# A change to a kernel

A Trainium2 kernel in Tile. Each change is traced through the code before it is run; then its result is given, and at the end why.

## The inputs

From the reference program:

~~~python
D_MODEL = 1024
BATCH = 1
SEQ = 256
DEPTH = 1
N_HEADS = 8
QK_NOPE_DIM = 64
QK_ROPE_DIM = 32
V_HEAD_DIM = 64
Q_LORA_RANK = 256
KV_LORA_RANK = 256
ROPE_THETA = 10000.0
ATTN_WIDTH = N_HEADS * V_HEAD_DIM
Q_BLOCK = 128
FOURIER_GROUPS = 8
FOURIER_GROUP_DIM = 64
FOURIER_WIDTH = FOURIER_GROUPS * FOURIER_GROUP_DIM
N_BRANCHES = 2
N_EXPERT_GROUPS = 4
EXPERTS_PER_GROUP = 8
N_EXPERTS = N_EXPERT_GROUPS * EXPERTS_PER_GROUP
TOP_K_INNER = 2
D_EXPERT = 256
N_ADA = 6
EPS = 1e-6
IN_SIZES = (Q_LORA_RANK, KV_LORA_RANK, QK_ROPE_DIM, FOURIER_WIDTH, N_BRANCHES * D_MODEL)
IN_SPLITS = tuple(int(v) for v in np.cumsum(IN_SIZES)[:-1])
IN_COLS = int(sum(IN_SIZES))
DEPTH_2 = 2
GRID_W = 64
CTX_LEN = 256
HEAD_DIM = 64
NA_HEADS = D_MODEL // 2 // HEAD_DIM
NA_WIN_ROWS = 8
NA_WIN_COLS = 16
DIFF_HEAD_DIM = 64
DIFF_V_DIM = 2 * DIFF_HEAD_DIM
DIFF_HEADS = D_MODEL // 2 // DIFF_V_DIM
NA_WIDTH = NA_HEADS * HEAD_DIM
DIFF_QK_WIDTH = DIFF_HEADS * 2 * DIFF_HEAD_DIM
N_MOD = 9
def setup_inputs(seed=0):
    out = dict(first_inputs(seed))
    for name, value in second_inputs(seed + 1).items():
        if name != "x":
            out[name + "_2"] = value
    return out
def setup_inputs(seed=0):
    import zlib
    import numpy as np
    out = dict(_drawn_inputs(seed))
    spreads = {}
    factors = {'g_norm_mix': 8.0,
     'g_q_lat': 8.0,
     'g_kv_lat': 8.0,
     'b_gates': 8.0,
     'g_norm_ffn': 2.821,
     'b_router_group': 6.133,
     'b_router_expert': 8.0,
     'na_rpb_2': 6.134}
    for name, (base, spread) in spreads.items():
        noise = np.random.default_rng([zlib.crc32(name.encode()), seed]).standard_normal(out[name].shape)
        drawn = base * np.exp(spread * noise) if base else spread * noise
        out[name] = __import__('jax').numpy.asarray(drawn.astype(out[name].dtype))
    for name, factor in factors.items():
        out[name] = (out[name] * factor).astype(out[name].dtype)
    return out
~~~

## The kernel

This version passes the check below. Parts that the changes do not touch are left out, as marked.

~~~python
import math
from contextlib import ExitStack, nullcontext
import numpy as np
import concourse.bass as bass
import concourse.tile as tile
from concourse import mybir
F32 = mybir.dt.float32
F32R = mybir.dt.float32r
I32 = mybir.dt.int32
ALU = mybir.AluOpType
AF = mybir.ActivationFunctionType
AX = mybir.AxisListType
D = 1024
T = 256
KD = 8
NE = 32
CAP = 64
DFF = 2816
EPS = 1e-6
THETA = 10000.0
def shape_constants():
    f = np.float32
    c = {}
    ident = np.eye(128)
    tri = (np.arange(128)[:, None] < np.arange(128)[None, :])
    d = np.arange(64)
    ang = 2 * np.pi * np.outer(d, d) / 64
    cd = np.zeros((128, 256))
    for g in range(2):
        s = slice(64 * g, 64 * g + 64)
        cd[s, 64 * g:64 * g + 64] = np.cos(ang) / 8
        cd[s, 128 + 64 * g:192 + 64 * g] = -np.sin(ang) / 8
    inv1 = (np.float32(THETA) ** (-np.arange(0, 32, 2, dtype=np.float32) / np.float32(32))).astype(f)
    rows = np.concatenate([inv1, np.arange(32, 0, -1), np.arange(4, 0, -1), 64.0 * np.arange(32), np.arange(32),
                           256.0 * np.arange(8)])
    slot = 128.0 * np.arange(16)[None, :] + np.arange(128)[:, None]
    qc = np.arange(64)
    start = np.clip(qc - 8, 0, 48)
    out = ~((qc[None, :] >= start[:, None]) & (qc[None, :] < start[:, None] + 16))
    sel = np.zeros((128, 2, 2))
    for h in range(2):
        for r in range(2):
            sel[64 * h + r, h, r] = sel[64 * h + 32 + r, h, r] = 1
    c["K_misc"] = np.concatenate(
        [ident, tri, cd, np.broadcast_to(rows, (128, rows.size)), sel.reshape(128, 4), slot], axis=1).astype(f)
    s = np.arange(256)
    ang = 2 * np.pi * (np.outer(s, s) % 256) / 256
    c["K_cs"] = (np.concatenate([np.cos(ang), np.sin(ang)], axis=1) / 16).astype(f)
    c["K_iota"] = np.broadcast_to(np.arange(256), (128, 256)).astype(f).copy()
    c["K_colout"] = np.concatenate([out[::-1], out[::-1]], axis=0).astype(np.int32)
    c["K_flip"] = np.kron(np.eye(2), np.eye(64)[::-1]).astype(f)
    t = np.arange(256)
    inv2 = (np.float32(THETA) ** (-np.arange(16, dtype=np.float32) / np.float32(16))).astype(f)
    a2 = np.concatenate([(t // 64).astype(f)[:, None] * inv2, (t % 64).astype(f)[:, None] * inv2], axis=1)
    c["K_rope2"] = np.stack([np.cos(a2.astype(np.float64)), np.sin(a2.astype(np.float64))], axis=1).astype(f)
    return c
NROW = 16 + 32 + 4 + 32 + 32 + 8
class Pool:
    def __init__(self, p, bufs):
        self.p, self.bufs = p, bufs
    def tile(self, shape, dt, tag=None, name=None, bufs=1):
        tag = tag or name
        return self.p.tile(list(shape), dt, tag=tag, name=name or tag, bufs=self.bufs.get(tag, bufs))
class Turns:
    def __init__(self, *pools):
        self.n = {}
        self.use(*pools)
    def use(self, *pools):
        self.pools = [(p[0], p[2:]) for p in pools for _ in range(p[1])]
    def tile(self, shape, dt, tag):
        i = self.n.get(tag, 0)
        self.n[tag] = i + 1
        p, own = self.pools[i % len(self.pools)]
        return p.tile(shape, dt, tag=own[0] if own else tag)
class Joined:
    def __init__(self, *parts):
        self.parts = parts
    def __getitem__(self, idx):
        a, c = idx
        j = c.start // 256
        return self.parts[j][a, slice(c.start - 256 * j, c.stop - 256 * j)]
class Background:
    def __init__(self):
        self.q, self.done, self.frac, self.hold = [], set(), 0.0, 0
        self.ctx = nullcontext
    def add(self, name, gen):
        self.q.append((name, gen))
    def step(self, n=1.0):
        if self.hold:
            self.hold -= 1
            return
        self.frac += n
        while self.frac >= 1 and self.q:
            self.frac -= 1
            self.one()
        self.frac = min(self.frac, 1.0)
    def one(self):
        name, gen = self.q[0]
        try:
            with self.ctx():
                next(gen)
        except StopIteration:
            self.q.pop(0)
            self.done.add(name)
    def need(self, *names):
        while not all(n in self.done for n in names):
            self.one()
def body(tc, A, out, dbg=None, stop=None):
    nc = tc.nc
    V, S, P, PE = nc.vector, nc.scalar, nc.gpsimd, nc.tensor
    es = ExitStack()
    dbg = dbg or (lambda n, ap: None)
    def dbg2(n, xs_):
        for t in range(2):
            dbg(n + str(t), xs_[t])
    def pool(stack, name, bufs=None, **k):
        return Pool(stack.enter_context(tc.tile_pool(name=name, bufs=1, **k)), bufs or {})
# ... lines 118 to 126 left out
    e0 = es.enter_context(ExitStack())
    c0p = pool(e0, "c0")
    nmm = [0, 6]
    def pmm(shape=(128, 512), dt=F32):
        nmm[0] = (nmm[0] + 1) % nmm[1]
        return psp.tile(shape, dt, tag="mm" if nmm[0] < 4 else "fl")
    def pfl(shape=(128, 512), dt=F32):
        return psp.tile(shape, dt, tag="fl")
    def ptr(shape=(128, 512), dt=F32):
        return psp.tile(shape, dt, tag="tr")
    def half(h):
        return slice(512 * h, 512 * h + 512)
    def tok(t):
        return slice(128 * t, 128 * t + 128)
    cc = cst.tile([128, 3, 8], F32, name="cc")
    for i, n in enumerate(["c", "c_2", "c_ctx_2"]):
        src = A[n] if n == "c_ctx_2" else A[n][0]
        (P if i else nc.sync).dma_start(cc[:, i, :], src.rearrange("(p j) -> p j", j=8))
    cact = cst.tile([128, 3, 8], F32, name="cact")
    for i in range(3):
        S.activation(cact[:, i, :], cc[:, i, :], AF.Silu)
    cs1 = c0p.tile([128, 8, 32], F32, name="cs1")
    cs2 = c0p.tile([128, 8, 32], F32, name="cs2")
    for t_, cols in ((cs1, [0]), (cs2, [1, 2])):
        V.memset(t_, 0.0)
        for i, ci in enumerate(cols):
            V.tensor_copy(t_[:, :, i], cact[:, ci, :])
    ident = cst.tile([128, 128], F32, name="ident")
    S.dma_start(ident, A["K_misc"][:, 0:128])
    misc = c0p.tile([128, 384 + NROW + 4], F32, name="misc")
    S.dma_start(misc, A["K_misc"][:, 128:512 + NROW + 4])
    tri, cdm = misc[:, 0:128], misc[:, 128:384]
    o = 384
    def nextcols(n):
        nonlocal o
        o += n
        return misc[:, o - n:o]
    inv1, desc32, desc4, base64, iota32, off256 = (nextcols(n) for n in (16, 32, 4, 32, 32, 8))
    sel = nextcols(4).rearrange("p (h r) -> p h r", h=2)
    sel_r = cst.tile([128, 2, 2], F32R, name="sel_r")
    V.tensor_copy(sel_r, sel)
    iota = c0p.tile([128, 256], F32, name="iota")
    ones = c0p.tile([128, 128], F32, name="ones")
    V.memset(ones, 1.0)
    one_r = cst.tile([128, 1], F32R, name="one_r")
    V.tensor_copy(one_r, ones[:, 0:1])
    stag = c0p.tile([128, 128], F32, name="stag")
    where = {}
    small = []
    ncol = 0
    for names, ap in ((("b_sh1", "b_sc1"), A["b_ada"][0, 0:2048].rearrange("(k p) -> k p", p=128)),
                      (("g_mix",), A["g_norm_mix"][0].rearrange("(k p) -> k p", p=128)),
                      (("g_q",), A["g_q_lat"][0].rearrange("(k p) -> k p", p=128)),
                      (("g_kv",), A["g_kv_lat"][0].rearrange("(k p) -> k p", p=128)),
                      ([f"g2_{i}{j}" for i in range(2) for j in range(3)],
                       A["norm_g_2"].rearrange("i j (k p) -> (i j k) p", p=128)),
                      (("subln",), A["diff_subln_g_2"]),
                      ([f"conv{j}" for j in range(3)], A["conv_w_2"][0].rearrange("j (k p) -> (j k) p", p=128))):
        n = ap.shape[0]
        small.append((stag[ncol:ncol + n], ap))
        for i, name in enumerate(names):
            where[name] = (ncol + i * (n // len(names)), n // len(names))
        ncol += n
    colv = cst.tile([128, ncol], F32, name="colv")
    def gcol(name):
        c0, n = where[name]
        return colv[:, c0:c0 + n]
    bg, fl = Background(), Background()
    rows = {}
    def gemv_pe(w2d, c0, st):
        ps = pmm()
        wv = w2d.rearrange("(p j) n -> p j n", j=8)
        for j in range(8):
            raw = rawp.tile([128, 1024], F32, tag="raw")
            nc.sync.dma_start(raw, wv[:, j, c0:c0 + 1024])
            for h in range(2):
                g = 2 * h + j % 2
                PE.matmul(ps[32 * g:32 * g + 32, :], st[:, j, :], raw[:, half(h)], start=j < 2, stop=j > 5)
            if j % 2 and j < 7:
                yield None
        yield ps
    def section_pe(name, w2d, c0, b1d, cidx):
        n = len(cidx)
        row = drp.tile([n, 1024], F32, name=f"row_{name}")
        for i in range(n):
            rows[name, i] = row[i:i + 1]
        for pg in gemv_pe(w2d, c0, cs1 if n == 1 else cs2):
            yield
        cp = [sm.tile([128, 512], F32R, tag=tag) for tag in ("rhi", "rlo")]
        split(pg, *cp)
        br = sm.tile([2, 1024], F32, name="gvb")
        nc.sync.dma_start(br[0:n], b1d[c0:c0 + 1024].rearrange("(o n) -> o n", o=1).to_broadcast([n, 1024]))
        for h in range(2):
            ps = ptr((n, 512))
            for i, c_ in enumerate(cp):
                PE.matmul(ps, sel_r[:, h, 0:n], c_, start=i == 0, stop=i == 1)
            V.tensor_tensor(br[0:n, half(h)], br[0:n, half(h)], ps, op=ALU.add)
        P.dma_start(row, br[0:n])
    def gemv(w2d, c0, b1d, cidx, early):
        accs = []
        for _ in cidx:
            acc = accp.tile([128, 1024], F32, tag="acc")
            P.memset(acc, 0.0)
            nc.sync.dma_start(acc[0:1, :], b1d[c0:c0 + 1024].rearrange("(o n) -> o n", o=1))
            accs.append(acc)
        wv = w2d.rearrange("(p j) n -> p j n", j=8)
        for j in range(8):
            raw = (rawp if early else mrawp).tile([128, 1024], F32, tag="raw")
            nc.sync.dma_start(raw, wv[:, j, c0:c0 + 1024])
            for acc, ci in zip(accs, cidx):
                V.scalar_tensor_tensor(acc, raw, cact[:, ci, j:j + 1], acc, op0=ALU.mult, op1=ALU.add)
            yield accs
    def section(name, w2d, c0, b1d, cidx, early=False):
        for accs in gemv(w2d, c0, b1d, cidx, early):
            yield
        for i, acc in enumerate(accs):
            row = drp.tile([1, 1024], F32, name=f"row_{name}{i}")
            rows[name, i] = row
            rs = sm.tile([2, 1024], F32, name="gvb")[0:1]
            for h in range(2):
                hi = sm.tile([128, 512], F32R, tag="rhi")
                lo = sm.tile([128, 512], F32R, tag="rlo")
# ... lines 249 to 255 left out
    def want(name, *a, pe=False, **k):
        bg.add(name, (section_pe if pe else section)(name, *a, **k))
    def bcrow(name, i=0):
        t = bcp.tile([128, 1024], F32, tag="bc")
        nc.sync.dma_start(t, rows[name, i].to_broadcast([128, 1024]))
        return t
    def ab(nsh, nsc, i, g, tag):
        st = sm.tile([16, 128], F32, name="abst", bufs=2)
        nc.sync.dma_start(st[0:8], rows[nsh, i].rearrange("o (k p) -> (o k) p", p=128))
        nc.sync.dma_start(st[8:16], rows[nsc, i].rearrange("o (k p) -> (o k) p", p=128))
        ps = ptr((128, 16))
        PE.transpose(ps, st, ident[:16, :16])
        r = sm.tile([128, 2, 8], F32, name=tag, bufs=2)
        V.scalar_tensor_tensor(r[:, 0, :], ps[:, 8:16], 1.0, g, op0=ALU.add, op1=ALU.mult)
        V.tensor_copy(r[:, 1, :], ps[:, 0:8])
        return r
    def rsqrt(v, n):
        z = sm.tile([128, n], F32, name=f"rs_z{n}", bufs=3)
        w = sm.tile([128, n], F32, name=f"rs_w{n}", bufs=3)
        vs = [v]
        for i in range(2):
            q = sm.tile([128, n], F32, name=f"rs_q{i}{n}", bufs=3)
            vs.append(q)
        V.tensor_scalar(z.bitcast(I32), v.bitcast(I32), 1, None, op0=ALU.arith_shift_right)
        V.tensor_scalar(z.bitcast(I32), z.bitcast(I32), -1, 0x5f3759df, op0=ALU.mult, op1=ALU.add)
# ... lines 281 to 290 left out
    def rms(xt, perm=False):
        xh = xhp.tile([128, 1024], F32, tag="xh")
        r = rms_r(xt, xh)
        if perm:
            V.tensor_scalar(xh.rearrange("t (j p) -> t j p", j=8), xt.rearrange("t (p j) -> t j p", j=8), r, -0.125, op0=ALU.mult, op1=ALU.mult)
        else:
            for h in range(2):
                V.tensor_scalar(xh[:, half(h)], xt[:, half(h)], r, -0.125, op0=ALU.mult, op1=ALU.mult)
        return xh
    def rms_r(xt, tmp):
        ss = sm.tile([128, 2], F32, name="ss", bufs=3)
        for h in range(2):
            S.activation(tmp[:, half(h)], xt[:, half(h)], AF.Square, scale=1.0 / 32, accum_out=ss[:, h:h + 1])
        v = sm.tile([128, 1], F32, name="rs_v", bufs=3)
        V.tensor_scalar(v, ss[:, 0:1], ss[:, 1:2], EPS, op0=ALU.add, op1=ALU.add)
        return rsqrt(v, 1)
    def tr4(src, k0, nk=4, alloc=ptr):
        ps = alloc((128, nk, 128))
        for k in range(nk):
            PE.transpose(ps[:, k, :], src[:, 128 * (k0 + k):128 * (k0 + k) + 128], ident)
        return ps
    def affine(i, dst, src, a, b):
        if i % 2:
            V.tensor_scalar(dst, src, a, b, op0=ALU.mult, op1=ALU.add)
        else:
            S.activation(dst, src, AF.Identity, scale=a, bias=b)
    def split(src, hi, lo):
        S.copy(hi, src)
        return V.tensor_tensor(lo, src, hi.bitcast(F32), op=ALU.subtract)
    def xpair(w, ntok, tag="xT"):
        return [(w.tile([128, 4, ntok], F32R, tag=tag + "h"), w.tile([128, 4, ntok], F32R, tag=tag + "l")) for _ in range(2)]
    def percol(pairs):
        return [(hi[:, k, :], lo[:, k, :]) for hi, lo in pairs for k in range(4)]
    def norm_T(w, xx, mod, alloc=ptr, wu=None):
        pairs = xpair(w, 256)
        for t in range(2):
            xh = rms(xx[t])
            for b in range(2):
                ps = tr4(xh, 4 * b, alloc=alloc)
                u = (wu or w).tile([128, 4, 128], F32, tag="u", bufs=2)
                for k in range(4):
                    affine(k, u[:, k, :], ps[:, k, :], mod[:, 0, 4 * b + k:4 * b + k + 1], mod[:, 1, 4 * b + k:4 * b + k + 1])
                last = split(u, pairs[b][0][:, :, tok(t)], pairs[b][1][:, :, tok(t)])
        bg.ctx = lambda: tc.issue_after(last.ins)
        return percol(pairs)
    def wrows(w2d, k0, nk, c0, n):
        return w2d[128 * k0:128 * (k0 + nk), c0:c0 + n].rearrange("(k p) n -> p k n", p=128)
    def wtile(w, w2d, k0, nk, c0, n, rawp=rawp):
        ws = w2d if isinstance(w2d, tuple) else (w2d,)
        step = 1024 // (n * len(ws)) or 1
        res = []
        for k in range(0, nk, step):
            m = min(step, nk - k)
            raw = rawp.tile([128, m, n * len(ws)], F32, tag="raw")
            for j, src in enumerate(ws):
                nc.sync.dma_start(raw[:, :, n * j:n * j + n], wrows(src, k0 + k, m, c0, n))
            hi = w.tile([128, m, n * len(ws)], F32R, tag="whi")
            lo = w.tile([128, m, n * len(ws)], F32R, tag="wlo")
# ... lines 349 to 351 left out
    def mm3(ps, xh, xl, wh, wl, start, stop):
        PE.matmul(ps, xh, wh, start=start, stop=False)
        PE.matmul(ps, xh, wl, start=False, stop=False)
        PE.matmul(ps, xl, wh, start=False, stop=stop)
    def tick(rate):
        bg.step(rate)
        fl.step(FLD)
    def proj(w, xT, w2d, c0, n, groups, rate=0.0, pre=None, blocks=None):
        blocks = blocks or list(range(0, len(xT), 4))
        last = blocks[-1] + 3
        res = {}
        ws = {}
        for g, tts in enumerate(groups):
            for t in tts:
                res[t] = pmm((128, n))
# ... lines 367 to 378 left out
    def resid(w, xt, cs_, ps, gate, s=None, tag="pr", bufs=2):
        tm = w.tile([128, 512], F32, tag=tag, bufs=bufs)
        if s is None:
            V.tensor_tensor(tm, ps, gate[:, cs_], op=ALU.mult)
        else:
            V.scalar_tensor_tensor(tm, ps, s, gate[:, cs_], op0=ALU.mult, op1=ALU.mult)
        V.tensor_tensor(xt[:, cs_], xt[:, cs_], tm, op=ALU.add)
    w_ada, b_ada, w_fin, b_fin = A["w_ada"][0], A["b_ada"][0], A["w_ada_final"], A["b_ada_final"]
    mw, mb = A["mod_w_2"], A["mod_b_2"]
    x = [xp.tile([128, 1024], F32, tag="x") for _ in range(2)]
    ab1 = cst.tile([128, 2, 8], F32, name="ab1")
    bm = sm.tile([128, 8], F32, name="bm")
    for s_ in (1, 0):
        for ps in gemv_pe(w_ada, 1024 * s_, cs1):
            pass
        cp = sm.tile([128, 512], F32, tag=("rlo", "rhi")[s_])
        S.copy(cp, ps)
        if s_:
            for t in range(2):
                nc.sync.dma_start(x[t], A["x"][0, tok(t), :])
            for dst, src in small:
                nc.sync.dma_start(dst, src)
            ps = ptr((128, ncol))
            PE.transpose(ps, stag[:ncol, :], ident[:ncol, :ncol])
            V.tensor_copy(colv, ps)
            V.scalar_tensor_tensor(bm, gcol("b_sc1"), 1.0, gcol("g_mix"), op0=ALU.add, op1=ALU.mult)
        ps = ptr((128, 8))
        for k in range(8):
            PE.matmul(ps[:, k:k + 1], cp[:, tok(k % 4)], sel[:, k // 4, 0:1], start=True, stop=True)
        if s_:
            V.tensor_tensor(ab1[:, 0, :], ps, gcol("g_mix"), op=ALU.mult)
            V.tensor_tensor(ab1[:, 0, :], ab1[:, 0, :], bm, op=ALU.add)
        else:
            V.tensor_tensor(ab1[:, 1, :], ps, gcol("b_sh1"), op=ALU.add)
    srcs = {"a": (w_ada, b_ada, [0]), "f": (w_fin, b_fin, [0]), "m": (mw[0], mb[0], [1, 2])}
    for n, src, s_, on_pe in FIRST:
        w_, b_, ci = srcs[src]
        want(n, w_, 1024 * s_, b_, ci, **{"pe" if on_pe else "early": True})
    for i in range(2):
        for s_ in range(0 if i else 3, 9):
            want(f"m{i}_{s_}", mw[i], 1024 * s_, mb[i], [1, 2] if i == 0 and s_ < 5 else [1])
    e1 = es.enter_context(ExitStack())
    w = pool(e1, "w1", dict(whi=4, wlo=4, xTh=2, xTl=2, zn=2, qk=2, pr=2, pT=3, acc=1))
# ... lines 422 to 424 left out
    brow = w.tile([4, 512], F32, tag="pr")
    nc.sync.dma_start(brow, A["b_gates"].rearrange("o (g n) -> (o g) n", g=4))
    bh = w.tile([4, 512], F32R, name="bh")
    bl = w.tile([4, 512], F32R, name="bl")
    split(brow, bh, bl)
    sel4 = w.tile([4, 4], F32R, name="sel4")
    V.tensor_copy(sel4, ident[0:4, 0:4])
    pos_i = w.tile([128, 2], I32, name="pos_i")
    with nc.allow_non_contiguous_dma("256 positions"):
        nc.sync.dma_start(pos_i, A["positions"][0].rearrange("(t p) -> p t", p=128))
    pos = w.tile([128, 2], F32, name="pos")
    V.tensor_copy(pos, pos_i)
    ang = w.tile([128, 2, 16], F32, name="ang")
    for t in range(2):
        V.tensor_scalar(ang[:, t, :], inv1, pos[:, t:t + 1], None, op0=ALU.mult)
    trig = w.tile([128, 2, 2, 16], F32, name="trig")
    parts = []
    rest = 2 * math.pi
    for _ in range(3):
        e = math.floor(math.log2(rest)) - 7
        q = math.floor(rest / 2.0 ** e) * 2.0 ** e
        parts.append(q)
        rest -= q
    parts.append(float(np.float32(rest)))
    MAGIC = 12582912.0
    for i, shift in enumerate([math.pi / 2, 0.0]):
        kk = w.tile([128, 2, 16], F32, name="kk")
        red = w.tile([128, 2, 16], F32, name="red", bufs=2)
        V.tensor_scalar(kk, ang, shift, 1.0 / (2 * math.pi), op0=ALU.add, op1=ALU.mult)
        V.tensor_scalar(kk, kk, MAGIC, None, op0=ALU.add)
        V.tensor_scalar(kk, kk, -MAGIC, None, op0=ALU.add)
        src = ang
        for q in parts:
            V.scalar_tensor_tensor(red, kk, -q, src, op0=ALU.mult, op1=ALU.add)
            src = red
        if shift:
            V.tensor_scalar(red, red, shift, None, op0=ALU.add)
# ... lines 462 to 464 left out
    def rope(dst, src, nh):
        cb = cos1.rearrange("p t (o f) -> p t o f", o=1).to_broadcast([128, 2, nh, 16])
        sb = sin1.rearrange("p t (o f) -> p t o f", o=1).to_broadcast([128, 2, nh, 16])
        x1, x2 = src[:, :, :, 0:16], src[:, :, :, 16:32]
        ta, tb, td = (w.tile([128, 2, nh, 16], F32, tag="pT") for _ in range(3))
        te = w.tile([128, 2, nh, 16], F32, tag="pr")
        V.tensor_tensor(ta, x1, cb, op=ALU.mult)
        V.tensor_tensor(tb, x2, sb, op=ALU.mult)
        V.tensor_tensor(td, x2, cb, op=ALU.mult)
        V.tensor_tensor(te, x1, sb, op=ALU.mult)
        V.tensor_tensor(dst[:, :, :, 0:16], ta, tb, op=ALU.subtract)
        V.tensor_tensor(dst[:, :, :, 16:32], td, te, op=ALU.add)
    bg.hold = 2
    psz = proj(w, uT, w_in, 0, 512, [[0], [1]], R1)
    pskr = proj(w, uT, w_in, 512, 32, [[0, 1]])
    wq = w.tile([128, 2, 768], F32, tag="gates", bufs=2)
    nc.sync.dma_start(wq, A["w_uq"][0].rearrange("(k p) h d -> p k (h d)", p=128))
    wkv = w.tile([128, 2, 2, 512], F32, tag="gates", bufs=2)
# ... lines 483 to 485 left out
    ss = w.tile([128, 4], F32, name="ss4")
    zn = [w.tile([128, 512], F32, tag="zn") for t in range(2)]
# ... lines 488 to 491 left out
    V.tensor_scalar(ss, ss, EPS, None, op0=ALU.add)
# ... lines 493 to 497 left out
    znT = accp.tile([128, 4, 256], F32, tag="acc")
    c0 = where["g_q"][0]
    for t in range(2):
        ps = tr4(zn[t], 0)
# ... lines 502 to 506 left out
    kr0 = w.tile([128, 2, 1, 32], F32, name="kr0")
    for t in range(2):
        V.tensor_copy(kr0[:, t, 0, :], pskr[t])
    kr = w.tile([128, 2, 1, 32], F32, name="kr")
    rope(kr, kr0, 1)
    qf = w.tile([128, 2, 8, 96], F32, name="qf")
    kf = w.tile([128, 2, 8, 96], F32, name="kf")
    vf = [w.tile([128, 512], F32, tag="zn") for t in range(2)]
# ... lines 515 to 520 left out
        ps = pmm()
# ... lines 522 to 524 left out
        ps = pmm()
# ... lines 526 to 531 left out
    fin = [xhp.tile([128, 512], F32, tag="xh") for _ in range(2)]
    for t in range(2):
        S.copy(fin[t], psf[t])
    cs = accp.tile([128, 2, 512], F32, tag="acc")
    nc.sync.dma_start(cs, A["K_cs"].rearrange("(t p) n -> p t n", p=128))
    fT = []
    def fourier(c):
        ps = pmm()
        for t in range(2):
            PE.matmul(ps, fin[t][:, 128 * c:128 * c + 128], cs[:, t, :], start=t == 0, stop=t == 1)
        f1 = w.tile([128, 512], F32, tag="f1")
        S.copy(f1, ps)
        ps2 = pmm((128, 256))
        PE.matmul(ps2, cdm[:, 0:128], f1[:, 0:256], start=True, stop=False)
        PE.matmul(ps2, cdm[:, 128:256], f1[:, 256:512], start=False, stop=True)
        pair = (w.tile([128, 256], F32R, tag="fTh", bufs=4), w.tile([128, 256], F32R, tag="fTl", bufs=4))
        split(ps2, *pair)
        fT.append(pair)
    gates = [w.tile([128, 2048], F32, tag="gates", bufs=2) for _ in range(2)]
    def gate_chunk(g):
        def pre(ps):
            PE.matmul(ps, sel4[:, g:g + 1].to_broadcast([4, 128]), bh, start=False, stop=False)
            PE.matmul(ps, sel4[:, g:g + 1].to_broadcast([4, 128]), bl, start=False, stop=True)
        pss = proj(w, uT, w_in, 1056 + 512 * g, 512, [[0, 1]], R1, pre)
        for t in range(2):
            S.copy(gates[t][:, 512 * g:512 * g + 512], pss[t])
    scale = 96.0 ** -0.5
    aT = []
    for hp in range(4):
        pTs = []
        for h in (2 * hp, 2 * hp + 1):
# ... lines 563 to 566 left out
            qk = w.tile([96, 2, 256], F32, tag="qk")
# ... lines 568 to 572 left out
            nm = w.tile([128, 2], F32, name="nm", bufs=2)
            sums = w.tile([128, 2], F32, name="sums", bufs=2)
            V.tensor_reduce(nm, ps, axis=AX.X, op=ALU.max)
            V.tensor_scalar(nm, nm, -scale, None, op0=ALU.mult)
            pr = w.tile([128, 2, 256], F32, tag="pr")
# ... lines 578 to 586 left out
            pT = w.tile([128, 2, 256], F32, tag="pT")
# ... lines 588 to 597 left out
        pair = (w.tile([128, 256], F32R, tag="aTh", bufs=4), w.tile([128, 256], F32R, tag="aTl", bufs=4))
# ... lines 599 to 607 left out
    rw = c0p.tile([128, 8, 36], F32, name="rw")
    nc.sync.dma_start(rw[:, :, 0:4], A["w_router_group"][0].rearrange("(p j) n -> p j n", j=8))
    nc.sync.dma_start(rw[:, :, 4:36], A["w_router_expert"][0].rearrange("(p j) g e -> p j (g e)", j=8))
    rb = c0p.tile([1, 36], F32, name="rb")
# ... lines 612 to 614 left out
    A2 = c0p.tile([128, 8], F32, name="A2")
    B2 = c0p.tile([128, 8], F32, name="B2")
    g2 = c0p.tile([128, 8], F32, name="g2")
# ... lines 618 to 620 left out
    V.scalar_tensor_tensor(A2, A2, 1.0, g2, op0=ALU.add, op1=ALU.mult)
    mrg = [w.tile([128, 1024], F32, tag="qk"[t] + "f") for t in range(2)]
    mT = xpair(w, 256)
    for h in range(2):
        pa = proj(w, aT, A["w_branch_attn"][0], 512 * h, 512, [[0, 1]], R1)
        pf = proj(w, fT, A["w_branch_fourier"][0], 512 * h, 512, [[0, 1]], R1)
        for t in range(2):
            tm = w.tile([128, 512], F32, tag="pr")
# ... lines 629 to 652 left out
    xc = [xcp.tile([128, 1024], F32, tag="xc") for _ in range(2)]
    tT = [w.tile([128, 4, 256], F32, tag="raw") for _ in range(2)]
    tT_d = drp.tile([128, 8, 256], F32, name="tT_d")
    xq = [(w.tile([128, 1024], F32R, name=f"xqh{t}"), w.tile([128, 1024], F32R, name=f"xql{t}")) for t in range(2)]
    slotid = w.tile([128, 16], F32, name="slotid")
# ... lines 658 to 669 left out
    def st(shape, name):
        return w.tile(shape, F32, name=name)
    def bro(ap2, n):
        return ap2.rearrange("p (t o) -> p t o", o=1).to_broadcast([128, 2, n])
    def rowc(ap, n):
        return ap.rearrange("p (o n) -> p o n", o=1).to_broadcast([128, 2, n])
    lg = ptr((128, 2, 36))
# ... lines 677 to 680 left out
    def first_max(v, n, desc, name, oh):
        mx = st([128, 2], name + "m")
        V.tensor_reduce(mx, v, axis=AX.X, op=ALU.max)
        V.tensor_tensor(oh, v, bro(mx, n), op=ALU.is_equal)
        V.tensor_tensor(oh, oh, rowc(desc, n), op=ALU.mult)
        mi = st([128, 2], name + "i")
        V.tensor_reduce(mi, oh, axis=AX.X, op=ALU.max)
        V.tensor_tensor(oh, oh, bro(mi, n), op=ALU.is_equal)
        return mx
    BIG = 1e30
# ... lines 691 to 697 left out
    O = st([128, 2, 2, 32], "O")
# ... lines 699 to 702 left out
    M = st([128, 2, 32], "M")
    V.tensor_tensor(M, O[:, 0], O[:, 1], op=ALU.add)
    ps = ptr((128, 3, 32))
# ... lines 706 to 714 left out
    V.tensor_tensor(dsl, dsl, ovf, op=ALU.add)
# ... lines 716 to 724 left out
    def router_rest():
        dia = w.tile([128, 4, 128], F32, tag="csg")
# ... lines 727 to 734 left out
        V.tensor_tensor(e2_, m2, m1, op=ALU.subtract)
# ... lines 736 to 738 left out
        V.tensor_reduce(den, gex, axis=AX.X, op=ALU.add)
# ... lines 740 to 746 left out
        for dst, wt in ((comb, wi.rearrange("p i t -> p (i t)")), (combo, wio)):
# ... lines 748 to 757 left out
    cmb_h = w.tile([128, 2, 32], F32R, name="cmb_h")
    cmb_l = w.tile([128, 2, 32], F32R, name="cmb_l")
    cnt_i = w.tile([128, 1], I32, name="cnt_i")
# ... lines 761 to 763 left out
    wg_, wu_, wd_ = A["w_expert_gate"][0], A["w_expert_up"][0], A["w_expert_down"][0]
    def onehot(dst, tmp, a0, a1, s1, s2):
        V.tensor_scalar(tmp, a0, s1, None, op0=ALU.is_equal)
        V.scalar_tensor_tensor(dst, a1, s2, tmp, op0=ALU.is_equal, op1=ALU.add)
    def load_gu(e_gate, e_up, b):
        raw = ering.tile([128, 2, 2, 256], F32, tag="raw")
        for i, src in enumerate((e_gate, e_up)):
            nc.sync.dma_start(raw[:, i], src.rearrange("(p j) n -> p j n", j=8)[:, 2 * b:2 * b + 2, :])
        return raw
    def load_dn(e_down, s_):
        raw = ering.tile([128, 1024], F32, tag="raw")
        nc.sync.dma_start(raw, e_down.rearrange("(p s) n -> p s n", s=2)[:, s_])
        return raw
    def hidden(pg, wcol, pre="", bufs=2):
        sg = w.tile([128, 256], F32, tag=pre + "sg", bufs=bufs)
        S.activation(sg, pg[:, 0:256], AF.Silu)
        hh = w.tile([128, 2, 128], F32, tag=pre + "hh", bufs=bufs)
        V.scalar_tensor_tensor(hh, pg[:, 256:512].rearrange("t (p s) -> t s p", s=2), wcol,
                               sg.rearrange("t (p s) -> t s p", s=2), op0=ALU.mult, op1=ALU.mult)
        return hh
    def hidden_T(hh, pre="", bufs=2):
        ps = ptr((128, 2, 128))
        for s_ in range(2):
            PE.transpose(ps[:, s_, :], hh[:, s_, :], ident)
        hT = w.tile([128, 2, 128], F32, tag=pre + "hT", bufs=bufs)
        V.tensor_copy(hT, ps)
        return hT
    def gather(g):
        for t in range(2):
            tmp = w.tile([128, 256], F32, tag="oh2")
            Sg = w.tile([128, 256], F32R, tag="Sg")
            onehot(Sg, tmp, iota, iota, ddg[:, t, g:g + 1], ddg[:, 2 + t, g:g + 1])
            Ss[g].append(Sg)
        for k2 in range(0, 8, 2):
            ps = pmm((128, 2, 256))
            for k in (k2, k2 + 1):
# ... lines 800 to 804 left out
                xg = w.tile([128, 256], F32, tag="XG")
                affine(k, xg, ps[:, k - k2, :], A2[:, k:k + 1], B2[:, k:k + 1])
                XGs[g].append(xg)
    def slot_weights(g):
        ps = ptr((128, 2, 2))
        for pl in range(2):
            p = 2 * g + pl
            n = 0
            for t in range(2):
                for c_ in (cmb_h, cmb_l):
                    PE.matmul(ps[:, pl, :], Ss[g][t][:, tok(pl)], c_[:, t, 2 * p:2 * p + 2], start=n == 0, stop=n == 3)
                    n += 1
        V.tensor_copy(wslot[0:64, 2 * g:2 * g + 2], ps[0:64, :, 0])
        V.tensor_copy(wslot[64:128, 2 * g:2 * g + 2], ps[64:128, :, 1])
    def overflow():
        most = nc.values_load(cnt_i[0:1, 0:1], min_val=0, max_val=T)
        with tc.If(most > CAP):
            for t in range(2):
                for h in range(2):
                    ox = w.tile([128, 512], F32, tag="o_w", bufs=2)
                    V.tensor_tensor(ox, xq[t][0][:, half(h)].bitcast(F32), xq[t][1][:, half(h)].bitcast(F32), op=ALU.add)
                    ps = tr4(ox, 0)
                    ot = w.tile([128, 4, 128], F32, tag="o_w", bufs=2)
# ... lines 828 to 830 left out
            ecur = w.tile([128, 1], F32, name="ecur")
            V.memset(ecur, -1.0)
            with tc.For_i(0, NE, 1) as e:
                V.tensor_scalar(ecur, ecur, 1.0, None, op0=ALU.add)
                pick = w.tile([128, 32], F32, name="o_pick")
                V.tensor_scalar(pick, iota32, ecur, None, op0=ALU.is_equal)
                we = w.tile([128, 2], F32, name="o_we")
                so = w.tile([128, 2, 32], F32, name="o_so")
# ... lines 839 to 843 left out
                for t in range(2):
                    pg = ptr()
                    for k in range(8):
                        ot = w.tile([128, 128], F32, name="o_t")
                        nc.sync.dma_start(ot, tT_d[:, k, tok(t)])
                        ow = w.tile([128, 2, 256], F32, tag="o_w", bufs=2)
# ... lines 850 to 853 left out
                    for h in range(2):
                        py = ptr()
                        for f in range(2):
                            ow = w.tile([128, 512], F32, tag="o_w", bufs=2)
# ... lines 858 to 860 left out
    hid = drp.tile([128, 22, 256], F32, name="hid")
    def ctx_up():
        wg, wu = A["ffn_w_gate_2"][0, 0], A["ffn_w_up_2"][0, 0]
        for fc in range(0, 22, 2):
            pss = []
            for src in (wg, wu):
# ... lines 867 to 875 left out
                if src is wg:
                    sg = w.tile([128, 2, 256], F32, tag="csg")
# ... lines 878 to 883 left out
    def expert_down(p):
        wdn = [[load_dn(wd_[e], s_) for e in (2 * p, 2 * p + 1)] for s_ in range(2)]
        hT = hidden_T(hhs[p])
        tmp = w.tile([128, 256], F32, tag="oh2")
        ST = w.tile([128, 256], F32R, tag="ST", bufs=2)
        onehot(ST, tmp, drow[:, 0, :], drow[:, 1, :], slotid[:, p:p + 1], slotid[:, p:p + 1])
        ys = []
        for h in range(2):
# ... lines 892 to 896 left out
            ys.append([w.tile([128, 512], F32R, tag=tag) for tag in ("yh", "yl")])
# ... lines 898 to 906 left out
    for g in range(8):
# ... lines 908 to 911 left out
        XG = XGs[g]
        for pl in range(2):
# ... lines 914 to 919 left out
            if p == 10:
                bg.need("scf", "shf")
                ering.use((rawp, RAW), (w, EW), (xhp, 2, "xh"))
                scb, shb = (accp.tile([128, 1024], F32, tag="acc") for _ in range(2))
                gfb = ering.tile([128, 1024], F32, tag="raw")
# ... lines 925 to 948 left out
    def final_norm():
        for t in range(2):
            xh = xhp.tile([128, 1024], F32, tag="xh")
            r = rms_r(x[t], xh)
            for h in range(2):
                V.scalar_tensor_tensor(xh[:, half(h)], x[t][:, half(h)], r, scb[:, half(h)], op0=ALU.mult, op1=ALU.mult)
                V.tensor_tensor(x[t][:, half(h)], xh[:, half(h)], shb[:, half(h)], op=ALU.add)
    def ctx_down():
        for h in range(2):
            ps = [pfl() for _ in range(2)]
            for f in range(0, 22, 2):
                hr = rawp.tile([128, 2, 256], F32, tag="raw")
                nc.sync.dma_start(hr, hid[:, f:f + 2, :])
                hi, lo = (w.tile([128, 2, 256], F32R, tag="csg") for _ in range(2))
# ... lines 963 to 972 left out
    def ffn(i, f, xT, gate, rate):
        wg, wu, wd = A["ffn_w_gate_2"][i, f], A["ffn_w_up_2"][i, f], A["ffn_w_down_2"][i, f]
        hT = []
        for fc in range(0, 22, 4):
            nf = min(4, 22 - fc)
            hs = [w.tile([128, 512], F32, tag="sg", bufs=3) for _ in range(2)]
# ... lines 979 to 996 left out
            for s2 in range(0, nf, 2):
# ... lines 998 to 1001 left out
                hi = w.tile([128, 2, 256], F32R, tag="hTh")
                lo = w.tile([128, 2, 256], F32R, tag="hTl")
# ... lines 1004 to 1007 left out
        ps = [[pmm() for _ in range(2)] for _ in range(2)]
# ... lines 1009 to 1033 left out
        def gate():
            bg.need(names[2])
            return bcrow(names[2])
# ... lines 1037 to 1068 left out
    lv = mrawp.tile([128, 4, 64], F32, tag="raw")
    nc.sync.dma_start(lv.rearrange("p a d -> p (a d)"), A["diff_lambda_2"].rearrange("o a d -> o (a d)").to_broadcast([128, 256]))
    lp = w.tile([128, 2, 64], F32, name="lp")
    V.tensor_tensor(lp, lv[:, 0:4:2, :], lv[:, 1:4:2, :], op=ALU.mult)
    ls = w.tile([128, 2], F32, name="ls")
    V.tensor_reduce(ls, lp, axis=AX.X, op=ALU.add)
    S.activation(ls, ls, AF.Exp)
    nlam = w.tile([128, 1], F32, name="nlam")
    V.tensor_tensor(nlam, ls[:, 1:2], ls[:, 0:1], op=ALU.subtract)
    V.tensor_scalar(nlam, nlam, -lam_init, None, op0=ALU.add)
    subg = w.tile([128, 1], F32, name="subg")
    V.tensor_scalar(subg, gcol("subln"), 1.0 - lam_init, None, op0=ALU.mult)
    rt = w.tile([128, 2, 2, 32], F32, name="rt2")
    nc.sync.dma_start(rt, A["K_rope2"].rearrange("(t p) i f -> p t i f", p=128))
    colout = w.tile([128, 64], I32, name="colout")
    nc.sync.dma_start(colout, A["K_colout"])
    flip = w.tile([128, 128], F32, name="flip")
    nc.sync.dma_start(flip, A["K_flip"])
    neg = w.tile([128, 64], F32, name="neg")
# ... lines 1088 to 1090 left out
    qT = {n: w.tile([128, 4, 256], F32, name=n) for n in ("qa", "qb")}
    kT = {n: w.tile([128, 4, 512], F32, name=n) for n in ("ka", "kb")}
    vv = {n: [w.tile([128, 512], F32, tag=n) for _ in range(4)] for n in ("va", "vb")}
    w_ai = A["attn_w_in_2"][0]
    def qkv(n, c0):
        pss = proj(wp, xT, w_ai, c0, 512, [[0, 1]] if n[0] == "q" else [[0, 1], [2, 3]], BG3)
        for t, ps in pss.items():
# ... lines 1098 to 1100 left out
            tk = xhp.tile([128, 512], F32, tag="xh")
            if n[1] == "b" and t < 2:
# ... lines 1103 to 1105 left out
                for dst, f1, f2, op in ((d1, cb, sb, ALU.subtract), (d2, sb, cb, ALU.add)):
                    ta = w.tile([128, 8, 32], F32, tag="pr")
                    tb = w.tile([128, 8, 32], F32, tag="pr")
# ... lines 1109 to 1118 left out
    ss8 = w.tile([128, 8], F32, name="ss8")
    dnb = bcp.tile([128, 2, 512], F32, tag="bc")
    dn = [dnb[:, t, :] for t in range(2)]
    for h in range(4):
        pT = xcp.tile([128, 4, 256], F32, tag="xc")
        for t in range(2):
            prs, rs = [], []
            for m in range(2):
# ... lines 1127 to 1129 left out
                nm = w.tile([128, 1], F32, name="nm", bufs=4)
                V.tensor_reduce(nm, ps, axis=AX.X, op=ALU.max)
                V.tensor_scalar(nm, nm, -0.125, None, op0=ALU.mult)
                pr = w.tile([128, 512], F32, tag="pr")
                su = w.tile([128, 1], F32, name="su", bufs=4)
# ... lines 1135 to 1153 left out
    V.tensor_scalar(ss8, ss8, EPS, None, op0=ALU.add)
    r8 = rsqrt(ss8, 8)
    for t in range(2):
        for h in range(4):
            V.tensor_scalar(dn[t][:, tok(h)], dn[t][:, tok(h)], r8[:, 4 * t + h:4 * t + h + 1], -0.125, op0=ALU.mult, op1=ALU.mult)
        ps = tr4(dn[t], 0)
        u = ff.tile([128, 4, 128], F32, tag="u", bufs=2)
        V.tensor_scalar(u, ps, subg, None, op0=ALU.mult)
        split(u, mT[1][0][:, :, tok(t)], mT[1][1][:, :, tok(t)])
    rpb = A["na_rpb_2"]
    for hp in range(4):
        pTs = [xcp.tile([128, 4, 256], F32, tag="xc") for _ in range(2)]
        bias = []
        for i in range(2):
            h = 2 * hp + i
            bi = w.tile([128, 6, 64], F32, tag="bias", bufs=2)
# ... lines 1170 to 1176 left out
        for t in range(2):
            for i in range(2):
# ... lines 1179 to 1183 left out
                pr = w.tile([128, 512], F32, tag="pr")
                nm = w.tile([128, 1], F32, name="nm", bufs=4)
                V.tensor_reduce(nm, ps, axis=AX.X, op=ALU.max)
                V.tensor_scalar(nm, nm, -0.125, None, op0=ALU.mult)
                su = w.tile([128, 1], F32, name="su", bufs=4)
# ... lines 1189 to 1201 left out
    for h in range(2):
        pss = proj(wp, mT, A["attn_w_out_2"][0], 512 * h, 512, [[0], [1]] if h else [[0, 1]], BG3, blocks=[4, 0])
        for t in range(2):
            resid(w, x[t], half(h), pss[t], gt)
# ... lines 1206 to 1218 left out
    uT = w.tile([128, 8, 258], F32, name="uT")
    P.memset(uT[:, :, 0:1], 0.0)
    P.memset(uT[:, :, 257:258], 0.0)
    vT = w.tile([128, 8, 256], F32, name="vT")
    for h in range(2):
        uk = [w.tile([128, 512], F32, tag="uk", bufs=4) for t in range(2)]
# ... lines 1225 to 1231 left out
        for k in range(4 * h, 4 * h + 4):
            for j in range(3):
                c0 = where[f"conv{j}"][0] + k
                cw = colv[:, c0:c0 + 1]
                if j == 0:
                    V.tensor_scalar(vT[:, k, :], uT[:, k, 0:256], cw, None, op0=ALU.mult)
                else:
                    V.scalar_tensor_tensor(vT[:, k, :], uT[:, k, j:j + 256], cw, vT[:, k, :], op0=ALU.mult, op1=ALU.add)
    mT2 = xpair(w, 256, "m")
    for h in range(2):
        pb = proj(wp, xT, w_ci, 512 * h, 512, [[0, 1]], 1.0)
        for t in range(2):
            bgt = w.tile([128, 512], F32, tag="uk", bufs=4)
            S.copy(bgt, pb[t])
            ps = tr4(bgt, 0)
            u = ff.tile([128, 4, 128], F32, tag="u", bufs=2)
# ... lines 1248 to 1252 left out
    for h in range(2):
        pss = proj(wp, mT2, A["conv_w_out_2"][0], 512 * h, 512, [[0], [1]] if h else [[0, 1]], 1.0)
        for t in range(2):
            resid(w, x[t], half(h), pss[t], gt)
    e3.close()
    lat_ffn(1, 1, 6, "g2_12", BG4)
    fgb = mrawp.tile([128, 1024], F32, tag="raw")
    nc.sync.dma_start(fgb, A["final_g_2"].rearrange("(o n) -> o n", o=1).to_broadcast([128, 1024]))
    V.tensor_scalar(fgb, fgb, -0.125, None, op0=ALU.mult)
    for t in range(2):
        xh = xhp.tile([128, 1024], F32, tag="xh")
# ... lines 1264 to 1268 left out
RAW, EW, AWB, FFB, YB = 8, 4, 3, 2, 2
LAG = 1
FLR, BGE, FLD, FL0 = 0.6, 1.0, 0.8, 3
BG1, BG2, BG3, BG4 = 2.3, 1.0, 1.2, 0.8
PIF = 2
TAIL = 2
XGN = 9
FIRST = (("gt1", "a", 2, 1), ("sh2", "a", 3, 1), ("sc2", "a", 4, 1), ("m0_0", "m", 0, 1), ("m0_1", "m", 1, 1), ("gt2", "a", 5, 0), ("m0_2", "m", 2, 1), ("scf", "f", 1, 1), ("shf", "f", 0, 1))
_INS = ['x', 'c', 'positions', 'w_ada', 'b_ada', 'g_norm_mix', 'w_in', 'g_q_lat', 'g_kv_lat', 'w_uq', 'w_uk', 'w_uv',
        'w_branch_attn', 'w_branch_fourier', 'b_gates', 'w_out', 'g_norm_ffn', 'w_router_group', 'b_router_group',
        'w_router_expert', 'b_router_expert', 'w_expert_gate', 'w_expert_up', 'w_expert_down', 'w_ada_final',
        'b_ada_final', 'g_norm_final', 'c_2', 'ctx_2', 'c_ctx_2', 'mod_w_2', 'mod_b_2', 'norm_g_2', 'ffn_w_gate_2',
        'ffn_w_up_2', 'ffn_w_down_2', 'attn_w_in_2', 'attn_w_out_2', 'na_rpb_2', 'diff_lambda_2', 'diff_subln_g_2',
        'conv_w_in_2', 'conv_w_out_2', 'conv_w_2', 'final_g_2']
_OUTS = [((1, 256, 1024), 'float32')]
def kernel(**inputs):
# ... lines 1285 to 1288 left out
    arrays, A = {}, {}
    given = {n: np.ascontiguousarray(inputs[n]) for n in _INS}
    given.update(shape_constants())
    for name, a in given.items():
        arrays[f"in_{name}_dram"] = a
        A[name] = nc.dram_tensor(f"in_{name}_dram", a.shape, mybir.dt.from_np(a.dtype), kind="ExternalInput").ap()
    shape, dtype = _OUTS[0]
    out = nc.dram_tensor("out_0_dram", shape, mybir.dt.from_np(np.dtype(dtype)), kind="ExternalOutput").ap()
    with _tile.TileContext(nc) as tc:
# ... lines 1298 to 1301 left out
~~~

## The check

Each version is built for the chip and then run in the instruction-level simulator with its race detector on. The run must end, and the outputs must be finite and agree with the reference within bounds. A version can fail by a data race, a semaphore race, a deadlock, NaN or inf, wrong values, a read of memory that it has not written, or a refusal by the build. The simulator fills memory that was never written with NaN and refuses most reads of bytes that still belong to an earlier tile. Tile gives a tile its slot at its first write; tiles of one tag take their slots in the order in which the code first writes them, while other ready work may be reordered; a deadlock over slots is found when the kernel is built. The race detector takes semaphore waits and drains, with what follows from them, as order. Queue order serves between TensorE's matmuls and transposes, except in the row-tile case below; on another engine it does not order a compute instruction's write after an earlier compute instruction's read, whatever the distance. It also counts as data races, when nothing orders them, two engines on one PSUM bank and 32-partition quadrant, reads included; two matmuls from different row tiles of one tiling mode into one bank and quadrant; and two Pool instructions in which different Q7 cores both read or both write the same 16 partitions, the cores being counted from each operand's start partition. A wait on an engine's compute instruction covers its earlier compute instructions. Most reads of SBUF or PSUM bytes last written under another tensor's name are refused, padding included.

## Change 1, to the kernel above

~~~diff
--- before.py
+++ after.py
@@ -54,6 +54,12 @@
     a2 = np.concatenate([(t // 64).astype(f)[:, None] * inv2, (t % 64).astype(f)[:, None] * inv2], axis=1)
     c["K_rope2"] = np.stack([np.cos(a2.astype(np.float64)), np.sin(a2.astype(np.float64))], axis=1).astype(f)
     return c
+SMALL = (("b_sh1", "b_sc1"), ("g_mix",), ("g_q",), ("g_kv",), [f"g2_{i}{j}" for i in range(2) for j in range(3)], ("subln",),
+         [f"conv{j}" for j in range(3)])
+def packed(a):
+    small = (a["b_ada"][0, 0:2048], a["g_norm_mix"], a["g_q_lat"], a["g_kv_lat"], a["norm_g_2"], a["diff_subln_g_2"], a["conv_w_2"])
+    return {"P_c": np.stack([np.reshape(a[n], (128, 8)) for n in ("c", "c_2", "c_ctx_2")], axis=1),
+            "P_small": np.concatenate([np.reshape(v, (-1, 128)) for v in small])}
 NROW = 16 + 32 + 4 + 32 + 32 + 8
 class Pool:
     def __init__(self, p, bufs):
@@ -139,9 +145,7 @@
     def tok(t):
         return slice(128 * t, 128 * t + 128)
     cc = cst.tile([128, 3, 8], F32, name="cc")
-    for i, n in enumerate(["c", "c_2", "c_ctx_2"]):
-        src = A[n] if n == "c_ctx_2" else A[n][0]
-        (P if i else nc.sync).dma_start(cc[:, i, :], src.rearrange("(p j) -> p j", j=8))
+    nc.sync.dma_start(cc, A["P_c"])
     cact = cst.tile([128, 3, 8], F32, name="cact")
     for i in range(3):
         S.activation(cact[:, i, :], cc[:, i, :], AF.Silu)
@@ -152,9 +156,7 @@
         for i, ci in enumerate(cols):
             V.tensor_copy(t_[:, :, i], cact[:, ci, :])
     ident = cst.tile([128, 128], F32, name="ident")
-    S.dma_start(ident, A["K_misc"][:, 0:128])
     misc = c0p.tile([128, 384 + NROW + 4], F32, name="misc")
-    S.dma_start(misc, A["K_misc"][:, 128:512 + NROW + 4])
     tri, cdm = misc[:, 0:128], misc[:, 128:384]
     o = 384
     def nextcols(n):
@@ -164,29 +166,19 @@
     inv1, desc32, desc4, base64, iota32, off256 = (nextcols(n) for n in (16, 32, 4, 32, 32, 8))
     sel = nextcols(4).rearrange("p (h r) -> p h r", h=2)
     sel_r = cst.tile([128, 2, 2], F32R, name="sel_r")
-    V.tensor_copy(sel_r, sel)
     iota = c0p.tile([128, 256], F32, name="iota")
     ones = c0p.tile([128, 128], F32, name="ones")
     V.memset(ones, 1.0)
     one_r = cst.tile([128, 1], F32R, name="one_r")
     V.tensor_copy(one_r, ones[:, 0:1])
-    stag = c0p.tile([128, 128], F32, name="stag")
+    ncol = A["P_small"].shape[0]
+    stag = c0p.tile([ncol, 128], F32, name="stag")
     where = {}
-    small = []
-    ncol = 0
-    for names, ap in ((("b_sh1", "b_sc1"), A["b_ada"][0, 0:2048].rearrange("(k p) -> k p", p=128)),
-                      (("g_mix",), A["g_norm_mix"][0].rearrange("(k p) -> k p", p=128)),
-                      (("g_q",), A["g_q_lat"][0].rearrange("(k p) -> k p", p=128)),
-                      (("g_kv",), A["g_kv_lat"][0].rearrange("(k p) -> k p", p=128)),
-                      ([f"g2_{i}{j}" for i in range(2) for j in range(3)],
-                       A["norm_g_2"].rearrange("i j (k p) -> (i j k) p", p=128)),
-                      (("subln",), A["diff_subln_g_2"]),
-                      ([f"conv{j}" for j in range(3)], A["conv_w_2"][0].rearrange("j (k p) -> (j k) p", p=128))):
-        n = ap.shape[0]
-        small.append((stag[ncol:ncol + n], ap))
+    o = 0
+    for names, n in zip(SMALL, (16, 8, 2, 2, 48, 1, 24)):
         for i, name in enumerate(names):
-            where[name] = (ncol + i * (n // len(names)), n // len(names))
-        ncol += n
+            where[name] = (o + i * (n // len(names)), n // len(names))
+        o += n
     colv = cst.tile([128, ncol], F32, name="colv")
     def gcol(name):
         c0, n = where[name]
@@ -394,12 +386,14 @@
         cp = sm.tile([128, 512], F32, tag=("rlo", "rhi")[s_])
         S.copy(cp, ps)
         if s_:
+            nc.sync.dma_start(ident, A["K_misc"][:, 0:128])
+            nc.sync.dma_start(stag, A["P_small"])
+            nc.sync.dma_start(misc, A["K_misc"][:, 128:512 + NROW + 4])
+            V.tensor_copy(sel_r, sel)
             for t in range(2):
                 nc.sync.dma_start(x[t], A["x"][0, tok(t), :])
-            for dst, src in small:
-                nc.sync.dma_start(dst, src)
             ps = ptr((128, ncol))
-            PE.transpose(ps, stag[:ncol, :], ident[:ncol, :ncol])
+            PE.transpose(ps, stag, ident[:ncol, :ncol])
             V.tensor_copy(colv, ps)
             V.scalar_tensor_tensor(bm, gcol("b_sc1"), 1.0, gcol("g_mix"), op0=ALU.add, op1=ALU.mult)
         ps = ptr((128, 8))
@@ -1289,6 +1283,7 @@
     arrays, A = {}, {}
     given = {n: np.ascontiguousarray(inputs[n]) for n in _INS}
     given.update(shape_constants())
+    given.update(packed(given))
     for name, a in given.items():
         arrays[f"in_{name}_dram"] = a
         A[name] = nc.dram_tensor(f"in_{name}_dram", a.shape, mybir.dt.from_np(a.dtype), kind="ExternalInput").ap()
~~~

### Trace

1. The hunks, in order.
 - Hunk 1 adds module-level `SMALL` (seven name groups) and `packed(a)`, which builds host arrays `P_c` and `P_small`.
 - Hunk 2: `cc` [128,3,8] is filled by one sync DMA from `P_c` instead of three DMAs on two queues.
 - Hunk 3 removes the two ScalarE-queue DMAs that filled `ident` and `misc`.
 - Hunk 4 removes the early `V.tensor_copy(sel_r, sel)`, shrinks `stag` to [ncol,128], takes `ncol` from `A["P_small"].shape[0]`, fills `where` from constants, and reuses the name `o`.
 - Hunk 5: inside `if s_:` the DMAs for `ident`, `stag` and `misc` and the `sel_r` copy appear. The seven small DMAs go, and the transpose reads all of `stag`.
 - Hunk 6: `given.update(packed(given))` in `kernel`.

2. `P_c`. Before, `src.rearrange("(p j) -> p j", j=8)` put element 8p+j of a 1024-vector at partition p, column j. `np.reshape(a[n], (128, 8))` is row-major, so entry [p,j] is also element 8p+j. The leading 1 of `c` and `c_2`, formerly stripped by `A[n][0]`, vanishes in the reshape. `c_ctx_2` was already a one-dimensional operand. The stack on axis 1 gives [128,3,8] with i = 0,1,2 for c, c_2, c_ctx_2, the order of the old enumerate. The DMA shapes agree, and the destination is written whole. The `S.activation(cact[:, i, :], cc[:, i, :], AF.Silu)` reads follow, and Tile draws the wait. There is one writer for all three reads, so nothing is left unwritten.

3. `P_small` row order. Rows by part:
 - `b_ada[0, 0:2048]`: 2048/128 = 16.
 - `g_norm_mix`: 8.
 - `g_q_lat`: 256/128 = 2, and `g_kv_lat`: 2.
 - `norm_g_2`: 2·3·1024/128 = 48, in (i j k) order, which is what the old rearrange produced.
 - `diff_subln_g_2`: 1 row of 128.
 - `conv_w_2`: 3·1024/128 = 24 in (j k) order.
 The sum is 101. The widths tuple `(16, 8, 2, 2, 48, 1, 24)` also sums to 101.

4. Could dropping the `[0]` on `g_norm_mix`, `g_q_lat`, `g_kv_lat` and `conv_w_2` bring in extra layers? For the first three, `DEPTH = 1` makes the leading dimension 1. For `conv_w_2` the leading size is not printed. The kernel uses only `[0]` of it, and likewise only `[0]` of `conv_w_in_2` and `attn_w_in_2`, with two layers in all, one of attention and one of convolution. Even a leading size of 2 would append 24 rows at the end, giving 125. That stays at or below 128 and leaves every `where` offset right, because conv is the last part. The question closes either way.

5. `where` offsets by hand. `b_sh1` is (0,8) and `b_sc1` (8,8); then `g_mix` (16,8), `g_q` (24,2), `g_kv` (26,2). `g2_00` is (28,8), and the last of that group, `g2_12`, is (68,8). `subln` is (76,1). `conv0` is (77,8), `conv1` (85,8), `conv2` (93,8), ending at 101. These match the row order of step 3. The old loop produced the same numbers from the same counts.

6. The name `o`. `nextcols` declares `nonlocal o` and increments it, so does `o = 0` break a later slice? All calls are evaluated eagerly. The generator over `(16, 32, 4, 32, 32, 8)` is unpacked by its assignment, and `sel = nextcols(4)` follows before the reset. The slices sit at 384..508 for the six and 508..512 for `sel`. No printed call comes after the reset, and `misc` has no columns left to hand out: 384 + 124 + 4 = 512. Closed by the position of `o = 0`.

7. Who reads `ident`, `misc` or `sel_r` before the new writes? Between the old place and the new one the text runs `V.memset(ones, 1.0)`, the `one_r` copy (from `ones`), function definitions, the `x`, `ab1` and `bm` tiles, and then `gemv_pe(w_ada, 1024 * s_, cs1)`. That generator reads `cs1` and `raw` and writes a `pmm` bank; no `ident` or `sel` appears in it. `ab`, `tr4` and `section_pe` read them but are only defined at that point. The first `want` comes after the loop, so no background generator runs earlier. `tri`, `cdm` and `sel` are views taken before any write, which is only naming; the write through `misc` has the same tile name.

8. The loop `for s_ in (1, 0)`. First trip, s_=1: eight raw DMAs and 16 matmuls, `S.copy(cp, ps)` into tag `rhi`, then `if s_:` holds.
 - `ident` is written from K_misc columns 0..127.
 - `stag` is written whole.
 - `misc` gets 512 columns from K_misc 128..639, since `512 + NROW + 4` = 640. The width is 384+124+4 = 512, so it matches.
 - `sel_r` then copies 4 columns of `misc`, and its bytes exist.
 The matmuls against `sel[:, k // 4, 0:1]` come after, still in the first trip. Second trip, s_=0: `if s_:` is skipped, and `sel` and `colv` already exist for `gcol("b_sh1")`. Had the order been (0, 1), `sel` would have been read unwritten; the order is (1, 0).

9. Transpose operands. `stag` is [101,128], the identity slice is [101,101] and the output `ptr((128, ncol))` is [128,101] fp32, 404 bytes, inside one 2 KiB bank. Everything starts at partition 0. The stationary and moving operands are the bytes the earlier form used; only the slice `[:ncol]` is gone because the tile now has exactly that height. No unwritten row of `stag` is read.

10. Does moving the loads onto the sync queue close a slot cycle? `ident`, `stag`, `misc` and `cc` have their own tags and no previous tile, so their DMAs wait for no slot. They stand behind the s_=1 raw loads, whose consumers need only `cs1` and `cc`; the `cc` DMA is issued ahead of all raws. For their slots the raws of s_=0 wait at most for matmuls of the s_=1 gemv. Those do not depend on `ident`. PE then needs `ident` and `stag`, both issued before the s_=0 raws in code, and without slot waits of their own. No cycle forms.

11. DMA legality. All are plain fp32 HBM to SBUF copies on SP with a contiguous last dimension. The `stag` load has 101 partitions. By the Trainium skill's page on DMA, k is the largest divisor up to 16 of the slowest dimension, so 101 runs on a single engine. That is slower, yet about 101 descriptors is far under 65,535. Completion still takes the full 16, so the transpose waits on all rows. Readers and writers are joined by Tile's semaphores; the removed DMAs took no hand-written wait with them.

12. Host side. `given` holds `c`, `c_2`, `c_ctx_2` and all seven small sources under `_INS` before `packed(given)` runs, and the update precedes the loop that makes DRAM tensors. The dtype stays float32. The rest of `kernel` is partly left out, including how `arrays` reaches the simulator; the K_ arrays take the same dictionary route. SBUF size per partition does not grow.

13. Weighing. No fault was found. The riskiest new access is the first read of `sel` and `ident` after their loads moved into the loop. The line that closes it is `for s_ in (1, 0):` with the loads ahead of `PE.transpose(ps, stag, ident[:ncol, :ncol])` in the first trip. What remains open is only the left-out code around `kernel`. The forecast is that the version passes with unchanged values.

Verdict before the run: it passes the check (chance of passing: 95 in 100).

### Result

The version passed the check.

## Why change 1 passed

A near version read memory that it had not written, or went out of bounds:

~~~text
RuntimeError: Attempt to read data for sbuf tensor misc_98 (id: 11) accessed memory that's uninitialized
~~~

From that version to this one:

~~~diff
--- before.py
+++ after.py
@@ -167,5 +167,4 @@
     sel = nextcols(4).rearrange("p (h r) -> p h r", h=2)
     sel_r = cst.tile([128, 2, 2], F32R, name="sel_r")
-    V.tensor_copy(sel_r, sel)
     iota = c0p.tile([128, 256], F32, name="iota")
     ones = c0p.tile([128, 128], F32, name="ones")
@@ -391,4 +390,5 @@
             nc.sync.dma_start(stag, A["P_small"])
             nc.sync.dma_start(misc, A["K_misc"][:, 128:512 + NROW + 4])
+            V.tensor_copy(sel_r, sel)
             for t in range(2):
                 nc.sync.dma_start(x[t], A["x"][0, tok(t), :])
~~~

The easiest place to break was the read of `misc` through `sel`. The change moves the only write of `misc` from the top of `body` into `if s_:`, but `sel` is just a view, so any reader left at the top would run ahead of its bytes.

The near version left `V.tensor_copy(sel_r, sel)` right after the `sel_r` tile, before any DMA had filled `misc`. Its run stopped with "sbuf tensor misc_98 (id: 11) accessed memory that's uninitialized". The differing lines only move that copy below `nc.sync.dma_start(misc, A["K_misc"][:, 128:512 + NROW + 4])`.

The deciding rule comes from the stated check and the message: most reads of never-written memory are refused, a `V.tensor_copy`'s among them. Tile orders a read after writes already traced, so it cannot make a copy wait for a DMA written later in the code.

The other readers are safe too. `gemv_pe` uses `cs1` and `raw` alone. The transpose and the matmuls on `sel[:, k // 4, 0:1]` follow the loads, because `for s_ in (1, 0)` enters the block on its first trip. `section_pe`, which reads `sel_r`, is queued by `want` only after the loop. The packed rows (16+8+2+2+48+1+24 = 101) match the `where` offsets.

On a chip. No chip run of this version is shown, and a pass in the simulator leaves that open.

The trace in hindsight. The forecast was right. Steps 7 and 8 decided it: they list the readers between the old and new places and put the `sel_r` copy after the `misc` load in the first trip. The near run confirms that this placement matters. The pass settles step 4's doubt about the leading size of `conv_w_2` only so far as either size gave right values; step 12 rested on left-out lines of `kernel`, and the pass shows that the new arrays reach the simulator. Step 11's single-engine load of 101 partitions is a speed matter that no run shows (not run).

To carry over. When a load is moved later in the code, list every reader of the tile, including one-time copies made through sliced views such as `sel`, and check that each now stands after the load.
